# A change to a kernel

A Trainium2 kernel in raw Bass. Each change is traced through the code before it is run; then its result is given, and at the end why.

## The inputs

From the reference program:

~~~python
D_MODEL = 1024
BATCH = 1
SEQ = 256
DEPTH = 2
GRID_W = 64
CTX_LEN = 256
RET_HEADS = 4
RET_QK_HEAD = 128
RET_V_HEAD = 256
RET_QK_WIDTH = RET_HEADS * RET_QK_HEAD
RET_V_WIDTH = RET_HEADS * RET_V_HEAD
CONV_WIDTH = 1024
CONV_TAPS = 3
D_FF = 2816
CHUNK = 128
N_MOD = 9
ROPE_BASE = 10000.0
NORM_EPS = 1e-6
IN_SECTIONS = (RET_QK_WIDTH, RET_V_WIDTH, RET_QK_WIDTH, RET_V_WIDTH, CONV_WIDTH, CONV_WIDTH, CONV_WIDTH, D_MODEL, D_MODEL)
IN_WIDTH = 2 * RET_QK_WIDTH + 2 * RET_V_WIDTH + 3 * CONV_WIDTH + 2 * D_MODEL
KV_WIDTH = RET_QK_WIDTH + RET_V_WIDTH
kernel_name = "hybrid_retention_shortconv_macaron_dit"
_drawn_inputs = setup_inputs
def setup_inputs(seed: int = 0) -> dict:
    key = jax.random.key(seed)
    ks = jax.random.split(key, 20)
    def nrm(k, shape, scale=1.0):
        return jax.random.normal(k, shape, jnp.float32) * scale
    base_decay = jnp.log1p(-jnp.power(2.0, -5.0 - jnp.arange(RET_HEADS, dtype=jnp.float32)))
    return {
        "x": nrm(ks[0], (BATCH, SEQ, D_MODEL)),
        "c": nrm(ks[1], (BATCH, D_MODEL)),
        "ctx": nrm(ks[2], (BATCH, CTX_LEN, D_MODEL)),
        "c_ctx": nrm(ks[3], (D_MODEL,)),
        "norm_w": 1.0 + nrm(ks[4], (DEPTH, 3, D_MODEL), 0.05),
        "w_mod": nrm(ks[5], (DEPTH, D_MODEL, N_MOD * D_MODEL), 0.3 * D_MODEL ** -0.5),
        "b_mod": nrm(ks[6], (DEPTH, N_MOD * D_MODEL), 0.02),
        "ffn1_w_up": nrm(ks[7], (DEPTH, D_MODEL, 2 * D_FF), D_MODEL ** -0.5),
        "ffn1_w_down": nrm(ks[8], (DEPTH, D_FF, D_MODEL), D_FF ** -0.5),
        "w_in": nrm(ks[9], (DEPTH, D_MODEL, IN_WIDTH), D_MODEL ** -0.5),
        "ret_log_decay": base_decay[None, None, :] * (1.0 + nrm(ks[10], (DEPTH, 2, RET_HEADS), 0.05)),
        "conv_w": nrm(ks[11], (DEPTH, CONV_TAPS, CONV_WIDTH), CONV_TAPS ** -0.5),
        "w_ret_out": nrm(ks[12], (DEPTH, RET_V_WIDTH, D_MODEL), RET_V_WIDTH ** -0.5),
        "w_conv_out": nrm(ks[13], (DEPTH, CONV_WIDTH, D_MODEL), CONV_WIDTH ** -0.5),
        "w_out": nrm(ks[14], (DEPTH, D_MODEL, D_MODEL), D_MODEL ** -0.5),
        "ffn2_w_up": nrm(ks[15], (DEPTH, D_MODEL, 2 * D_FF), D_MODEL ** -0.5),
        "ffn2_w_down": nrm(ks[16], (DEPTH, D_FF, D_MODEL), D_FF ** -0.5),
        "final_norm_w": 1.0 + nrm(ks[17], (D_MODEL,), 0.05),
    }
def setup_inputs(seed=0):
    import zlib
    import numpy as np
    out = dict(_drawn_inputs(seed))
    spreads = {}
    factors = {'c_ctx': 3.007, 'norm_w': 2.982}
    for name, (base, spread) in spreads.items():
        noise = np.random.default_rng([zlib.crc32(name.encode()), seed]).standard_normal(out[name].shape)
        drawn = base * np.exp(spread * noise) if base else spread * noise
        out[name] = __import__('jax').numpy.asarray(drawn.astype(out[name].dtype))
    for name, factor in factors.items():
        out[name] = (out[name] * factor).astype(out[name].dtype)
    return out
~~~

## The kernel

This version passes the check below. Parts that the changes do not touch are left out, as marked.

~~~python
import math
from contextlib import ExitStack
import numpy as np
import concourse.bass as bass
from concourse import mybir
F32 = mybir.dt.float32
F32R = mybir.dt.float32r
ACT = mybir.ActivationFunctionType
ALU = mybir.AluOpType
AXX = mybir.AxisListType.X
P = 128
D = 1024
# ... lines 13 to 15 left out
DEPTH = 2
HEADS, DK, DV = 4, 128, 256
FF = 2816
# ... lines 19 to 22 left out
UW = 1024
SLOTS = 6
LEAD = 3
SECTIONS = 9
# ... lines 27 to 58 left out
HALF = 256
# ... lines 60 to 64 left out
        self.bank, self.use = bank, use
class Stage:
    def __init__(self, kind, layer, T, which=0):
        self.kind, self.layer, self.T, self.which = kind, layer, T, which
# ... lines 69 to 101 left out
def plan():
    p = Plan()
    def stage(kind, layer, T, units, operands=0, which=0):
        s = Stage(kind, layer, T, which)
        s.u, s.n, s.o = p.u, units, p.o
        s.pr, s.gt, s.hc, s.mix, s.score, s.ov, s.on, s.hh = p.pr, p.gt, p.hc, p.mix, p.score, p.ov, p.on, p.hh
# ... lines 108 to 122 left out
    for layer in range(DEPTH):
        last = layer == DEPTH - 1
# ... lines 125 to 161 left out
        after = p.stages[at + 1] if at + 1 < len(p.stages) else None
# ... lines 163 to 169 left out
        elif s.kind in ("up", "k"):
# ... lines 171 to 221 left out
        elif s.kind in ("conv", "gates"):
# ... lines 223 to 234 left out
        elif s.kind in ("down", "out"):
# ... lines 236 to 283 left out
def build(nc, x, c, ctx_in, c_ctx, norm_w, w_mod, b_mod, up1, down1, w_in, log_decay, conv_w,
# ... lines 285 to 296 left out
    XN = place("XN", [P, KT, 2, 512], F32, cursor[0])
    Y = place("Y", [P, KT, 2, 512], F32R)
# ... lines 299 to 321 left out
    XROWS = place("XROWS", [P, 4, D], F32, zone + 65536)
# ... lines 323 to 327 left out
    SQOUT = [place(f"SQOUT{t}", [P, D], F32, zone + 90112 + 4096 * t) for t in range(2)]
# ... lines 329 to 332 left out
    RAWP, LOP, HIP = [[place(f"{n}{i}", [P, KT, 2 * P], dt, cursor[0] + 4 * UW * (SLOTS * m + 2 * i)) for i in range(2)]
# ... lines 334 to 336 left out
    TMP = place("TMP", [P, 4, 512])
# ... lines 338 to 349 left out
    MODS = place("MODS", [P, DEPTH * SECTIONS, 2, KT])
    AMUL = place("AMUL", [P, 2, KT])
    GATE = place("GATE", [P, 2, KT])
    SC = place("SC", [P, 2, KT])
    SS4 = place("SS4", [P, 4])
    LG = place("LG", [P, DEPTH * 2 * HEADS])
# ... lines 356 to 360 left out
    with es:
        B = [es.enter_context(nc.psum_tensor(f"bank{i}", [P, 512], F32)) for i in range(8)]
        def sem(name):
            return es.enter_context(nc.semaphore(name))
        raw_landed = [sem(f"raw_landed{s}") for s in range(SLOTS + 5)]
        mod_landed = [sem(f"mod_landed{s}") for s in range(2)]
        drained = [sem(f"drained{b}") for b in range(8)]
        wm_landed = [sem(f"wm_landed{b}") for b in range(16)]
        c_landed, vec_landed, keep_landed, lg_landed, mixc_landed = (
            sem("c_landed"), sem("vec_landed"), sem("keep_landed"), sem("lg_landed"), sem("mixc_landed"))
        x_landed = [sem("x_landed"), sem("ctx_landed")]
        gate_done, half_copied, taken = sem("gate_done"), sem("half_copied"), sem("taken")
        gates_set, gate_rows, final_landed = sem("gates_set"), sem("gate_rows"), sem("final_landed")
        ht_turned, row_done, xrow_done, xsq_done, ssb_done = (
            sem("ht_turned"), sem("row_done"), sem("xrow_done"), sem("xsq_done"), sem("ssb_done"))
        xroot_done, xinv_done, xn_left, xn_right, xn_turned, scaled, dense = (
            sem("xroot_done"), sem("xinv_done"), sem("xn_left"), sem("xn_right"), sem("xn_turned"), sem("scaled"),
            sem("dense"))
        hi_done, lo_done, unit_done, half_done, tail_added, high_added = (
            sem("hi_done"), sem("lo_done"), sem("unit_done"), sem("half_done"), sem("tail_added"), sem("high_added"))
        prod_done, ophi_done, oplo_done, mix_done = (
            sem("prod_done"), sem("ophi_done"), sem("oplo_done"), sem("mix_done"))
        sq_done, sqsum_done, ss_done, rb_done = (
            sem("sq_done"), sem("sqsum_done"), sem("ss_done"), sem("rb_done"))
        y_done, yhi_done, ylo_done, amul_done, gate_set = (
            sem("y_done"), sem("yhi_done"), sem("ylo_done"), sem("amul_done"), sem("gate_set"))
        rot_landed = [sem("k_swapped"), sem("q_swapped")]
        rope_part, rope_done = sem("rope_part"), sem("rope_done")
        kq_hi, kq_lo = sem("kq_hi"), sem("kq_lo")
        v_hi, v_lo, p_hi, p_lo = sem("v_hi"), sem("v_lo"), sem("p_hi"), sem("p_lo")
        exp_done, dec_part, dec_done = sem("exp_done"), sem("dec_part"), sem("dec_done")
        score_done, ov_done, osq_done, osum_done, on_done = (
            sem("score_done"), sem("ov_done"), sem("osq_done"), sem("osum_done"), sem("on_done"))
        hss_done, hrb_done = sem("hss_done"), sem("hrb_done")
        half_row_done, half_scaled, half_base_done = (
            sem("half_row_done"), sem("half_scaled"), sem("half_base_done"))
        mod_step, mod_fin, mod_spread, mods_ready = (
            sem("mod_step"), sem("mod_fin"), sem("mod_spread"), sem("mods_ready"))
        mod_summed = sem("mod_summed")
        small_set, vec_turned, x_turned = (
            sem("small_set"), sem("vec_turned"), sem("x_turned"))
        c_turned, sc_wide, wm_used, cols_done, mods0_done = (
            sem("c_turned"), sem("sc_wide"), sem("wm_used"), sem("cols_done"), sem("mods0_done"))
        x_summed, ctx_summed, x_rooted, x_inverse, diag_done, rb0_done = (
# ... lines 405 to 411 stand in the diff
        left_done, right_done, out_stored = sem("left_done"), sem("right_done"), sem("out_stored")
        block = es.enter_context(nc.Block())
        UP, DOWN = (up1, up2), (down1, down2)
        last_u = pl.u
        def spare(tensor, j, n):
            return tensor[:, j:j + n, :, HALF:2 * HALF]
        def strip(slot, raw=False):
            home = (S if raw else Z) if slot < SLOTS + 4 else (XN if raw else Y)
# ... lines 420 to 449 left out
        TCOLS = (slice(0, P), slice(P, 2 * P))
        HCOLS = (slice(0, HALF), slice(HALF, 2 * HALF))
# ... lines 452 to 474 left out
        def _(sp):
            def load(u, src):
                slot = pl.slot[u]
                if u in pl.spreads:
                    sp.wait_ge(mod_fin, 8 * (pl.spreads[u] - 1))
                    for j in range(1, 4):
                        for q in range(4):
                            sp.dma_start(MRQ[32 * q:32 * q + 32, j, :], MRQ[32 * (q ^ j):32 * (q ^ j) + 32, 0, :]
                                         ).then_inc(mod_spread, 16)
                if pl.prior[u] is not None:
                    sp.wait_ge(unit_done, pl.prior[u] + 1)
# ... lines 486 to 488 left out
                else:
                    dst = dst.rearrange("p c a n -> p (c a) n")
                    if src.shape[1] == KT:
                        for e in range(2):
                            sp.dma_start(dst[:, :, e * P:(e + 1) * P], src.rearrange("p (b e) n -> p b e n", e=2)[:, :, e, :]
# ... lines 494 to 496 left out
                sp.dma_start(dst, src).then_inc(raw_landed[slot], 16)
# ... lines 498 to 500 left out
            for t, src in enumerate((x[0], ctx_in[0])):
                sp.dma_start(XROWS[:, 2 * t:2 * t + 2, :], src.rearrange("(t p) d -> p t d", p=P)
                             ).then_inc(x_landed[t], 16)
                if t == 0:
                    sp.dma_start(CK[:], keep_in).then_inc(keep_landed, 16)
            for s in stages:
                if s.kind == "ada":
                    up_s, wu = follows(s), UP[0][0]
                    def load_mod(b):
                        g, sec, k0 = b // 4, 1 - b % 4 // 2, 4 * (b % 2)
# ... lines 511 to 525 stand in the diff
                        load(s.u + cc, block_of(w, 0, KT, (cc // 2) * P + (cc % 2) * FF))
                elif s.rows:
                    w = (w_out[s.layer] if s.kind == "out" else DOWN[s.which][s.layer])
                    for cc in range(s.n):
                        load(s.u + cc, w.rearrange("(k p) n -> p k n", p=P)[:, cc:cc + 1, :])
                elif s.kind == "down":
                    w = DOWN[s.which][s.layer]
# ... lines 533 to 535 left out
                elif s.kind in ("k", "q", "g", "out", "conv", "gates"):
# ... lines 537 to 541 left out
                    if s.kind == "conv":
                        r = stages[stages.index(s) - 2]
                        sp.wait_ge(ov_done, r.ov + r.nO * HEADS)
                    for cc in range(s.n):
                        if s.wide and s.kind == "conv" and cc == 12:
                            sp.wait_ge(gates_set, 2)
                            sp.wait_ge(ov_done, pl.ov)
                            for i in range(2):
                                sp.dma_start(MODACC[0:1, i, :], MR[:, KT * i:KT * i + KT]).then_inc(gate_rows, 16)
                            sp.dma_start(final_row, final_w.partition_broadcast(P).rearrange("p (j n) -> p j n", n=HALF)
                                         ).then_inc(final_landed, 16)
                        if s.wide and s.kind == "gates" and cc < 7:
                            sp.wait_ge(gate_rows, 32 + 16 * cc)
                            n = 2 ** cc
                            sp.dma_start(MODACC[n:2 * n, :, :], MODACC[0:n, :, :]).then_inc(gate_rows, 16)
# ... lines 557 to 563 left out
                elif s.kind == "final":
                    for t in range(2):
                        sp.wait_ge(left_done, t + 1)
                        sp.dma_start(out[0, t * P:(t + 1) * P, 0:512], TMP[:, 2 * t, :]).then_inc(out_stored, 16)
                    sp.wait_ge(out_stored, 64)
        @block.tensor
        def _(pe):
# ... lines 571 to 576 left out
            def wide_unit(u, bank, X, cols, operands):
                pe.wait_ge(hi_done, u + 1)
# ... lines 579 to 582 left out
                pe.wait_ge(lo_done, u + 1)
# ... lines 584 to 586 left out
            def unit(s, cc, acc, X, k0=0, nk=KT, first=True, end=True, operands=None):
# ... lines 588 to 592 left out
                pe.wait_ge(lo_done, u + 1)
# ... lines 594 to 621 left out
            def first_four(s, after_out, between):
                for cc in range(3):
                    bank_wait(pe, s.acc[cc])
                pe.wait_ge(lo_done, s.u + 3)
                for h, cols in enumerate(HCOLS):
# ... lines 627 to 633 left out
                    if h == 0:
                        bank_wait(pe, s.acc[3])
                        pe.wait_ge(lo_done, s.u + 4)
# ... lines 637 to 642 left out
            def last_half(s, tail, X, h, cols):
                acc = s.half_acc[h][0]
                bank_wait(pe, acc)
                for part, u in enumerate(tail):
                    nk = min(KT, JF - KT * part)
                    pe.wait_ge(hi_done, u + 1)
# ... lines 649 to 651 left out
                    pe.wait_ge(lo_done, u + 1)
# ... lines 653 to 685 left out
            def row_stage(s, X, operands, between=None):
                last = s.n - 5
                for k in range(last):
                    pe.wait_ge(lo_done, s.u + k + 1)
# ... lines 690 to 695 left out
                for i in range(4):
# ... lines 697 to 699 left out
                    for k in range(last, s.n):
                        if i == 0:
                            pe.wait_ge(lo_done, s.u + k + 1)
# ... lines 703 to 718 left out
            def row_units(s, t, between=None):
                if t == 0:
                    for cc in range(4):
                        bank_wait(pe, s.acc[cc])
                        pe.wait_ge(lo_done, s.u + cc + 1)
# ... lines 724 to 740 left out
            def keep_clock(n, bank=6):
                for _ in range(n):
                    mm(B[bank][:, 0:P], ONES[:], ONES[:], start=True, stop=True)
            def sumsq(s, h):
                bank_wait(pe, follows(s).ss_acc[h])
                pe.wait_ge(sqsum_done, last_add(s, h))
                cols = HCOLS[h]
                mm(B[4][:, 0:HALF], ONES[:], SQACC[:, cols], start=True, stop=True).then_inc(ss_done, 1)
            pe.wait_ge(small_set, 1)
            keep_clock(16, 3)
# ... lines 751 to 754 left out
            keep_clock(6, 3)
            for s in stages:
                T = s.T
                if s.kind == "ada":
                    up_s = follows(s)
                    def modulation(b):
                        g, sec = b // 4, 1 - b % 4 // 2
                        acc = s.rows[g]
                        if b % 4 == 0:
                            bank_wait(pe, acc)
                        pe.wait_ge(wm_landed[b], 16)
                        for kk in range(4):
                            ins = mm(B[acc.bank][32 * kk:32 * kk + 32, 0:GROUP], SCW[:, 4 * (b % 2) + kk, sec, :],
                                     WM[b][:, kk, :], start=(b % 4 == 0), stop=(b % 4 == 3),
                                     tile_position=(0, 32 * kk))
                        ins.then_inc(wm_used, 1)
                    def columns(g):
                        acc = s.cols_acc[g]
                        bank_wait(pe, acc)
                        drain_wait(pe, s.rows[g])
                        for m in range(2):
# ... lines 776 to 793 stand in the diff
                        for cc in units:
# ... lines 795 to 802 stand in the diff
                    for half in range(2):
                        pe.wait_ge(x_landed[half], 16)
                        for k in range(KT):
                            if half == 0:
                                bank_wait(pe, s.turn[k])
                            for t in range(2 * half, 2 * half + 2):
                                ins = nc.tensor.transpose(B[s.turn[k].bank][:, t * P:(t + 1) * P],
                                                          XROWS[:, t, k * P:(k + 1) * P], ident)
                            if half == 1:
                                ins.then_inc(x_turned, 1)
                    bank_wait(pe, s.vec_acc)
                    pe.wait_ge(vec_landed, 16 * 5)
                    for g in range(2):
# ... lines 816 to 830 stand in the diff
                    keep_clock(6, s.turn[7].bank)
# ... lines 832 to 839 stand in the diff
                        columns(g + 1)
                        high_low(2 * g + 1, four)
                        low_high(2 * g + 1, four)
                    high_high(KT - 2, four)
                    high_low(KT - 2, four)
                    low_high(KT - 2, four)
                    for cc in range(4):
                        high_high(KT - 1, (cc,))
                        high_low(KT - 1, (cc,))
                        low_high(KT - 1, (cc,))
                elif s.kind in ("up", "k"):
# ... lines 851 to 858 left out
                    for cc in range(4, s.n):
                        unit(s, cc, s.acc[cc], Y)
                elif s.kind == "q":
                    for cc in range(4):
                        unit(s, cc, s.acc[cc], Y)
                elif s.kind == "v":
                    for cc in range(8):
                        half, kp = cc // 4, cc % 4
                        u = s.u + cc
                        pe.wait_ge(lo_done, u + 1)
                        for kk in range(2):
                            k = 2 * kp + kk
                            for tt in range(4):
                                if k == 0:
                                    bank_wait(pe, s.acc[4 * half + tt])
                                for a, w in ((0, 0), (0, 1), (1, 0)):
                                    ins = mm(B[s.acc[4 * half + tt].bank][:], Y[:, k, a, tt * P:(tt + 1) * P],
# ... lines 876 to 967 left out
                elif s.kind in ("down", "out"):
# ... lines 969 to 980 left out
                    for h, cols in enumerate(HCOLS):
                        for i, u in enumerate(tail):
# ... lines 983 to 987 left out
                            if h == 0:
                                pe.wait_ge(lo_done, u + 1)
# ... lines 990 to 999 left out
        def _(act):
            A = nc.scalar.activation
            split_at = [0]
            def split_upto(u):
                while split_at[0] <= min(u, last_u - 1):
# ... lines 1005 to 1007 left out
                    A(weights(v, 0), raw_weights(v), ACT.Copy).then_inc(hi_done, 1)
# ... lines 1009 to 1019 left out
            def square(s, n, h, acc):
# ... lines 1021 to 1031 left out
                else:
                    if n > 2:
                        act.wait_ge(sqsum_done, s.add[n - 2, None])
                    dst = TMP[:, n % 2, cols]
                A(dst, H[:, n, cols], ACT.Square).then_inc(sq_done, 1)
# ... lines 1037 to 1040 left out
            def y_hi(s, h, ks):
                cols = HCOLS[h]
                which = 2 * s.which if s.kind == "up" else 1
                shift = MODS[:, SECTIONS * s.layer + 3 * which, h, :]
                for k in ks:
                    act.wait_ge(y_done, KT * s.halves[h] + k + 1)
                    A(Y[:, k, 0, cols], TMP[:, k % 4, cols], ACT.Identity, bias=shift[:, k:k + 1]).then_inc(yhi_done, 1)
# ... lines 1048 to 1050 left out
            def first_upper(s, cc, dst):
                act.wait_ge(left_units, 3 * s.border + cc + 1)
                A(dst[:, HCOLS[0]], B[s.acc[cc].bank][:, HALF:2 * HALF], ACT.Copy).then_inc(first_copied, 1)
                act.wait_ge(unit_done, s.u + cc + 1)
                A(dst[:, HCOLS[1]], B[s.second[cc].bank][:, HALF:2 * HALF], ACT.Copy).then_inc(first_copied, 1)
# ... lines 1056 to 1061 left out
            def row_square(r, t, c):
# ... lines 1063 to 1066 left out
                A(halves2(CV[:]), xrow(t, c), ACT.Square, accum_out=SS4[:, 2 * t + c:2 * t + c + 1]).then_inc(xsq_done, 1)
            def row_base(r, t):
                act.wait_ge(xsq_done, 4 * r + 2 * t + 1)
                A(SSB[:, t:t + 1], SS4[:, 2 * t:2 * t + 1], ACT.Identity, bias=EPST[:, 0:1], scale=1.0 / D).then_inc(ssb_done, 1)
            def row_root(r, t):
                act.wait_ge(xsq_done, 4 * r + 2 * t + 2)
                act.wait_ge(ssb_done, 2 * r + t + 1)
                A(RT4[:, t:t + 1], SS4[:, 2 * t + 1:2 * t + 2], ACT.Sqrt, bias=SSB[:, t:t + 1], scale=1.0 / D
# ... lines 1075 to 1080 left out
            def y_rows(s, t, ks):
                for k in ks:
                    act.wait_ge(y_done, KT * s.halves[t] + k + 1)
                    A(Y[:, k, 0, TCOLS[t]], TMP[:, k % 4, 0:P], ACT.Copy).then_inc(yhi_done, 1)
# ... lines 1085 to 1103 left out
                act.dma_start(CROWS[r:r + KT, :], src.rearrange("(r p) -> r p", p=P)).then_inc(c_landed, 16)
            for g, parts in enumerate((
                    ((b_mod[0], 0), (norm_w.rearrange("l i d -> (l i d)"), 72), (final_w, 120)),
                    ((b_mod[1], 0), (conv_w.rearrange("l i d -> (l i d)"), 72)))):
# ... lines 1108 to 1126 stand in the diff
                    def rows_out(g):
                        acc = s.rows[g]
                        act.wait_ge(wm_used, 4 * g + 4)
# ... lines 1130 to 1140 stand in the diff
                    def y0(*ks):
# ... lines 1142 to 1163 stand in the diff
                    if s.joint:
                        A(RT4[:, 3:4], EPST[:, 0:1], ACT.Silu)
                        split_upto(s.u + 4)
# ... lines 1167 to 1172 stand in the diff
                            upper_half(s, cc, TMP[:, o % 2, HALF:2 * HALF])
                            if j > 0:
                                operand_hi(s, o - 1, Z, product=s.pr + j)
                            drain_wait(act, s.acc[cc])
# ... lines 1177 to 1224 left out
                elif s.rows:
# ... lines 1226 to 1228 left out
                    for t in range(2):
# ... lines 1230 to 1234 left out
                        else:
                            for e in range(2):
                                act.wait_ge(xrow_done, 8 + e)
                                act.wait_ge(xsq_done, 7 + e)
                                A(CV[:, 0:HALF], xrow(1, 1)[:, e, :], ACT.Square, accum_out=SSQ[:, e:e + 1]).then_inc(xsq_done, 1)
# ... lines 1240 to 1295 left out
                elif s.kind == "v":
                    act.wait_ge(mixc_landed, 16 * (s.layer + 1))
                    act.wait_ge(lg_landed, 16)
# ... lines 1299 to 1465 left out
        def _(dve):
# ... lines 1467 to 1531 left out
            def norm_scale(s):
                which = 2 * s.which if s.kind == "up" else 1
# ... lines 1534 to 1545 left out
            def norm(s, h, before=None):
                which = 2 * s.which if s.kind == "up" else 1
                shift = section(s.layer, 3 * which)
                cols, y = HCOLS[h], KT * s.halves[h]
                def y_lo(k):
                    dve.wait_ge(yhi_done, y + k + 1)
                    V_.scalar_tensor_tensor(Y[:, k, 1, cols], TMP[:, k % 4, cols], shift[:, h, k:k + 1],
                                            Y[:, k, 0, cols].bitcast(F32), ALU.add, ALU.subtract).then_inc(ylo_done, 1)
                for k in range(KT):
                    if k >= 4:
                        dve.wait_ge(ylo_done, y + k - 3)
                    V_.scalar_tensor_tensor(TMP[:, k % 4, cols], H[:, k, cols], AMUL[:, h, k:k + 1], RB[:, cols],
                                            ALU.mult, ALU.mult).then_inc(y_done, 1)
# ... lines 1559 to 1568 left out
            def set_gate(s):
# ... lines 1570 to 1572 left out
                V_.tensor_scalar(GATE[:], section(s.layer, sec), factor, None, ALU.mult).then_inc(gate_set, 1)
# ... lines 1574 to 1603 left out
            def row_residual(s, r, t, c):
# ... lines 1605 to 1610 left out
                V_.tensor_tensor(part, halves2(B[acc.bank][:]), gate_row(r, c), ALU.mult).then_inc(drained[acc.bank], 1)
                drain_wait(dve, acc)
                V_.tensor_tensor(xrow(t, c), part, xrow(t, c), ALU.add).then_inc(xrow_done, 1)
            def last_residual(s, e):
                part, x = PARTS[:, 1, :, HALF:2 * HALF], xrow(1, 1)
                if e == 0:
                    dve.wait_ge(half_row_done, 1)
                    V_.tensor_tensor(part, halves2(B[s.acc[3].bank][:]), gate_row(1, 1), ALU.mult).then_inc(half_scaled, 1)
                    dve.wait_ge(half_scaled, 1)
                    V_.tensor_tensor(x, part, x, ALU.add).then_inc(xrow_done, 1)
                else:
# ... lines 1622 to 1626 left out
                    V_.tensor_tensor(x[:, 1, :], part[:, 1, :], x[:, 1, :], ALU.add).then_inc(xrow_done, 1)
# ... lines 1628 to 1630 left out
            def xn_rows(t):
# ... lines 1632 to 1634 left out
                V_.tensor_scalar(halves2(SQACC[:]), xrow(t, 0), RT4[:, t:t + 1], None, ALU.mult).then_inc(xn_left, 1)
# ... lines 1636 to 1658 left out
            def merge(s, cc, src, dst=None):
                dve.wait_ge(half_copied, s.hc + cc + 1)
                acc = s.acc[cc]
                V_.tensor_tensor(src if dst is None else dst, B[acc.bank][:, 0:HALF], src, ALU.add
# ... lines 1663 to 1678 left out
            for sec in range(2):
                V_.tensor_copy(SCW[:, :, sec, 2 * sec:2 * sec + 2], SC[:].rearrange("p c k -> p k c")).then_inc(sc_wide, 1)
            for s in stages:
                T, cols = s.T, s.cols
                if s.kind == "ada":
                    def mods0(g):
                        acc = s.cols_acc[g]
                        dve.wait_ge(cols_done, g + 1)
                        drain_wait(dve, s.vec_acc)
                        bias = VT[:, VT_BMOD[0]:VT_BMOD[0] + 2 * KT].rearrange("p (s k) -> p s k", s=2)[:, :, 2 * g:2 * g + 2]
                        total = B[acc.bank][:, 0:8].rearrange("p (m s c) -> p s c m", s=2, c=2)
                        for sec in (1, 0):
                            ins = V_.tensor_tensor(MODS[:, sec, :, 2 * g:2 * g + 2], total[:, sec, :, :],
                                                   bias[:, sec:sec + 1, :].broadcast_to([P, 2, 2]), ALU.add)
                            if sec:
                                ins.then_inc(scale_set, 1)
                        ins.then_inc(drained[acc.bank], 1)
                        dve.wait_ge(scale_set, g + 1)
                        drain_wait(dve, acc)
# ... lines 1698 to 1714 stand in the diff
                            dve.wait_ge(xn_done, k + 1)
                            if k >= 4:
                                dve.wait_ge(y0_lo, k - 3)
                            for h, cs in enumerate(HCOLS):
                                V_.tensor_scalar(TMP[:, k % 4, cs], XN[:, k, 1, cs], AMUL[:, h, k:k + 1],
# ... lines 1720 to 1726 stand in the diff
                    def xn(*ks):
                        for k in ks:
# ... lines 1729 to 1736 stand in the diff
                            V_.tensor_copy(H[:, k, :], B[s.turn[k].bank][:]).then_inc(drained[s.turn[k].bank], 1)
                    h_copy(2)
                    dve.wait_ge(x_rooted, 1)
                    V_.reciprocal(RT4[:], RT4[:]).then_inc(x_inverse, 1)
                    dve.wait_ge(x_inverse, 1)
                    for t in range(4):
                        V_.tensor_scalar(DIAG[:, t * P:(t + 1) * P], CK[:, CK_ID:CK_ID + P], RT4[:, t:t + 1], None,
                                         ALU.mult).then_inc(diag_done, 1)
                    dve.wait_ge(vec_turned, 2)
                    V_.tensor_copy(VT[:, 0:248], B[6][:, 0:248]).then_inc(drained[6], 1)
                    h_copy(4)
# ... lines 1748 to 1767 stand in the diff
                    if s.joint:
                        split_upto(s.u + 4)
                    for cc in range(s.n):
                        u, o = s.u + cc, s.o + cc // 2
# ... lines 1772 to 1774 left out
                        elif s.wide:
# ... lines 1776 to 1780 left out
                            V_.tensor_tensor(TMP[:, 2 + o % 2, cols], TMP[:, 2 + o % 2, HALF:2 * HALF], TMP[:, o % 2, cols],
                                             ALU.mult).then_inc(prod_done, 1)
                        elif s.joint and cc % 2 == 0 and cc < 3:
                            merge_first(s, cc, TMP[:, o % 2, :])
                        elif s.joint and cc == 1:
# ... lines 1786 to 1789 left out
                            V_.tensor_tensor(TMP[:, 2 + o % 2, cols], TMP[:, 2 + o % 2, cols], TMP[:, o % 2, cols], ALU.mult
                                             ).then_inc(first_prod, 1)
                        elif cc % 2 == 1:
# ... lines 1793 to 1799 left out
                            V_.tensor_tensor(TMP[:, 2 + o % 2, cols], B[s.acc[cc].bank][:, cols], TMP[:, o % 2, cols],
                                             ALU.mult).then_inc(drained[s.acc[cc].bank], 1)
# ... lines 1802 to 1835 left out
                elif s.rows:
# ... lines 1837 to 1840 left out
                    for t in range(2):
                        for c in range(2 - t):
                            row_residual(s, 1, t, c)
                            dve.wait_ge(xrow_done, 4 + 2 * t + c + 1)
                            V_.tensor_tensor(halves2(TMP[:, 2 * t + c, :]), xrow(t, c), final_row[:, 2 * c:2 * c + 2, :],
                                             ALU.mult).then_inc(scaled, 1)
# ... lines 1847 to 2149 left out
~~~

## The check

Each version is built for the chip and then run in the instruction-level simulator with its race detector on. The run must end, and the outputs must be finite and agree with the reference within bounds. A version can fail by a data race, a semaphore race, a deadlock, NaN or inf, wrong values, a read of memory that it has not written, or a refusal by the build. The simulator fills memory that was never written with NaN and refuses most reads of bytes that still belong to an earlier tile.

## Change 1, to the kernel above

~~~diff
--- before.py
+++ after.py
@@ -405,7 +405,7 @@
             sem("x_summed"), sem("ctx_summed"), sem("x_rooted"), sem("x_inverse"), sem("diag_done"), sem("rb0_done"))
         xn_done, full_done, y0_hi, y0_lo, scale_set = (
             sem("xn_done"), sem("full_done"), sem("y0_hi"), sem("y0_lo"), sem("scale_set"))
-        pair_hi_done, pair_lo_done = sem("pair_hi_done"), sem("pair_lo_done")
+        pair_hi_done, pair_lo_done, y0_right = sem("pair_hi_done"), sem("pair_lo_done"), sem("y0_right")
         left_units, first_copied, first_gate, first_prod, keys_copied = (
             sem("left_units"), sem("first_copied"), sem("first_gate"), sem("first_prod"), sem("keys_copied"))
         pair_landed = [[sem(f"pair_landed{i}{g}") for g in range(4)] for i in range(2)]
@@ -511,15 +511,18 @@
                         w = w_mod[0].rearrange("(k p) n -> p k n", p=P)
                         sp.dma_start(WM[b][:], w[:, k0:k0 + 4, sec * D + g * GROUP:sec * D + (g + 1) * GROUP]
                                      ).then_inc(wm_landed[b], 16)
-                    def load_pair(i, g):
+                    def load_pair(i, ks):
                         v = wu.rearrange("(k p) n -> p k n", p=P)
-                        sp.dma_start(RAWP[i][:, 2 * g:2 * g + 2, :], v[:, 2 * g:2 * g + 2, i * FF:i * FF + 2 * P]
-                                     ).then_inc(pair_landed[i][g], 16)
+                        sp.dma_start(RAWP[i][:, ks, :], v[:, ks, i * FF:i * FF + 2 * P]).then_inc(pair_landed[i][ks.start // 2], 16)
                     for g in range(4):
                         for b in range(4 * g, 4 * g + 4):
                             load_mod(b)
-                        for i in range(2):
-                            load_pair(i, g)
+                        if g < 2:
+                            for i in range(2):
+                                load_pair(i, slice(g, g + 1))
+                        if g:
+                            for i in range(2):
+                                load_pair(i, slice(2 * g, 2 * g + 2))
                 elif s.kind == "up":
                     w = UP[s.which][s.layer]
                     for cc in range(0 if s.halves else 4, s.n):
@@ -776,18 +779,22 @@
                             ins = mm(B[acc.bank][:, 4 * m:4 * m + 4], ADAROWS[:, g % 2, m * P:(m + 1) * P],
                                      CK[:, CK_COMB:CK_COMB + 4], start=True, stop=True)
                         ins.then_inc(cols_done, 1)
-                    def pair_ready(done, last, g, i):
-                        if g < 3:
-                            pe.wait_ge(done, 2 * g + i + 1)
+                    def pair_ready(done, last, k, i):
+                        if k < 2:
+                            pe.wait_ge(done, 2 * k + i + 1)
+                        elif k < 6:
+                            pe.wait_ge(done, k + 2 + i + 1)
                         else:
                             pe.wait_ge(last, 2 * i + 2)
                     def high_high(k, units):
-                        pe.wait_ge(y0_hi, 2 * k + 2)
+                        pe.wait_ge(y0_hi, 2 * k + 1)
+                        if k == 0:
+                            pe.wait_ge(y0_right, 1)
                         for cc in units:
                             if k == 0:
                                 bank_wait(pe, up_s.acc[cc])
-                            if k % 2 == 0:
-                                pair_ready(pair_hi_done, hi_done, k // 2, cc % 2)
+                            if k % 2 == 0 or k == 1:
+                                pair_ready(pair_hi_done, hi_done, k, cc % 2)
                             mm(B[cc][:], wblock(cc, 0, k), Y[:, k, 0, :], start=(k == 0), stop=False)
                     def high_low(k, units):
                         pe.wait_ge(y0_lo, k + 1)
@@ -795,8 +802,8 @@
                             mm(B[cc][:], wblock(cc, 0, k), Y[:, k, 1, :], start=False, stop=False)
                     def low_high(k, units):
                         for cc in units:
-                            if k % 2 == 0:
-                                pair_ready(pair_lo_done, lo_done, k // 2, cc % 2)
+                            if k % 2 == 0 or k == 1:
+                                pair_ready(pair_lo_done, lo_done, k, cc % 2)
                             ins = mm(B[cc][:], wblock(cc, 1, k), Y[:, k, 0, :], start=False, stop=(k == KT - 1))
                             if k == KT - 1:
                                 ins.then_inc(unit_done, 1)
@@ -816,15 +823,14 @@
                         n = P if g == 0 else 120
                         nc.tensor.transpose(B[6][:, g * P:g * P + n], VROWS[0:n, g, :], ident[0:n, 0:n]
                                             ).then_inc(vec_turned, 1)
+                    pe.wait_ge(sc_wide, 2)
+                    modulation(0)
+                    modulation(1)
                     bank_wait(pe, s.rb_acc)
                     pe.wait_ge(diag_done, 4)
                     mm(B[s.rb_acc.bank][:], ONES[:], DIAG[:], start=True, stop=True).then_inc(rb0_done, 1)
-                    pe.wait_ge(sc_wide, 2)
-                    modulation(0)
-                    modulation(1)
                     modulation(2)
                     drain_wait(pe, s.turn[7])
-                    keep_clock(2, s.turn[7].bank)
                     modulation(3)
                     keep_clock(2, s.turn[7].bank)
                     columns(0)
@@ -832,8 +838,12 @@
                     four = (0, 2, 1, 3)
                     for g in range(3):
                         high_high(2 * g, four)
-                        high_low(2 * g, four)
-                        low_high(2 * g, four)
+                        if g == 0:
+                            low_high(0, four)
+                            high_low(0, four)
+                        else:
+                            high_low(2 * g, four)
+                            low_high(2 * g, four)
                         for b in range(4 * g + 4, 4 * g + 8):
                             modulation(b)
                         high_high(2 * g + 1, four)
@@ -1108,19 +1118,14 @@
                 for src, r in parts:
                     rows = src.rearrange("(r p) -> r p", p=P)
                     act.dma_start(VROWS[r:r + rows.shape[0], g, :], rows).then_inc(vec_landed, 16)
-            lg = log_decay.rearrange("l d h -> (l d h)")
-            act.dma_start(LG[:], lg.partition_broadcast(P)).then_inc(lg_landed, 16)
             act.wait_ge(small_set, 2)
             A(RT4[:, 0:1], EPST[:, 0:1], ACT.Silu)
             act.wait_ge(c_turned, 1)
             A(SC[:].rearrange("p c k -> p (c k)"), B[6][:, 0:2 * KT], ACT.Silu).then_inc(drained[6], 1)
             A(RT4[:, 1:2], EPST[:, 0:1], ACT.Sqrt)
             act.wait_ge(x_landed[0], 16)
-            for t in range(3):
-                if t == 2:
-                    act.wait_ge(x_landed[1], 16)
-                    act.wait_ge(x_summed, 1)
-                A(SQOUT[t % 2][:], XROWS[:, t, :], ACT.Square, accum_out=SS4[:, t:t + 1]).then_inc(x_summed, 1)
+            for t in range(2):
+                A(SQOUT[t][:], XROWS[:, t, :], ACT.Square, accum_out=SS4[:, t:t + 1]).then_inc(x_summed, 1)
             for s in stages:
                 T, cols = s.T, s.cols
                 if s.kind == "ada":
@@ -1130,11 +1135,10 @@
                         if g >= 2:
                             act.wait_ge(cols_done, g - 1)
                         A(ADAROWS[:, g % 2, :], B[acc.bank][:, 0:GROUP], ACT.Copy).then_inc(drained[acc.bank], 1)
-                    def pair_hi(i, g):
-                        ks = slice(2 * g, 2 * g + 2)
-                        act.wait_ge(pair_landed[i][g], 16)
+                    def pair_hi(i, ks):
+                        act.wait_ge(pair_landed[i][ks.start // 2], 32 if ks.start == 1 else 16)
                         ins = A(HIP[i][:, ks, :], RAWP[i][:, ks, :], ACT.Copy)
-                        if g < 3:
+                        if ks.start < 6:
                             ins.then_inc(pair_hi_done, 1)
                         else:
                             ins.then_inc(hi_done, 2)
@@ -1142,22 +1146,26 @@
                         for k in ks:
                             act.wait_ge(mods0_done, k // 2 + 1)
                             act.wait_ge(xn_done, k + 1)
-                            for h, cs in enumerate(HCOLS):
+                            for h, cs in enumerate(HCOLS[:1] if k == 0 else HCOLS):
                                 A(Y[:, k, 0, cs], XN[:, k, 1, cs], ACT.Identity, bias=MODS[:, 0, h, k:k + 1],
                                   scale=AMUL[:, h, k:k + 1]).then_inc(y0_hi, 1)
                     def h_copy(*ks):
                         for k in ks:
                             act.wait_ge(x_turned, k + 1)
                             A(H[:, k, :], B[s.turn[k].bank][:], ACT.Copy).then_inc(drained[s.turn[k].bank], 1)
-                    act.wait_ge(x_summed, 3)
-                    act.wait_ge(ctx_summed, 1)
+                    act.wait_ge(x_summed, 2)
+                    act.wait_ge(ctx_summed, 2)
                     A(RT4[:], SS4[:], ACT.Sqrt, bias=EPST[:, 0:1], scale=1.0 / D).then_inc(x_rooted, 1)
-                    h_copy(0, 3, 1, 7, 5, 6)
+                    h_copy(3, 0, 1, 7, 5, 6)
                     for g in range(4):
                         rows_out(g)
-                        pair_hi(0, g)
-                        pair_hi(1, g)
+                        pairs = slice(2 * g, 2 * g + 2) if g else slice(0, 1)
+                        pair_hi(0, pairs)
+                        pair_hi(1, pairs)
                         y0(2 * g, 2 * g + 1)
+                        if g == 0:
+                            pair_hi(0, slice(1, 2))
+                            pair_hi(1, slice(1, 2))
                     split_at[0] = 4
                     split_upto(4)
                 elif s.kind == "up":
@@ -1167,6 +1175,9 @@
                     for cc in range(s.n):
                         j, o = cc // 2, s.o + cc // 2
                         step(s.u + cc)
+                        if cc == 8 and s.layer == 0 and s.which == 0:
+                            lg = log_decay.rearrange("l d h -> (l d h)")
+                            act.dma_start(LG[:], lg.partition_broadcast(P)).then_inc(lg_landed, 16)
                         if cc % 2 == 0 and s.wide:
                             if j > 1:
                                 act.wait_ge(gate_done, s.gt + j - 1)
@@ -1698,17 +1709,24 @@
                         w = VT[:, VT_NORM + 2 * g:VT_NORM + 2 * g + 2].rearrange("p (c m) -> p c m", c=1).broadcast_to([P, 2, 2])
                         V_.scalar_tensor_tensor(AMUL[:, :, 2 * g:2 * g + 2], MODS[:, 1, :, 2 * g:2 * g + 2], 1.0, w,
                                                 ALU.add, ALU.mult).then_inc(mods0_done, 1)
-                    def pair_lo(i, g):
-                        ks = slice(2 * g, 2 * g + 2)
-                        if g < 3:
-                            dve.wait_ge(pair_hi_done, 2 * g + i + 1)
+                    def pair_lo(i, ks):
+                        k = ks.start
+                        if k < 2:
+                            dve.wait_ge(pair_hi_done, 2 * k + i + 1)
+                        elif k < 6:
+                            dve.wait_ge(pair_hi_done, k + 2 + i + 1)
                         else:
                             dve.wait_ge(hi_done, 2 * i + 2)
                         ins = V_.tensor_tensor(LOP[i][:, ks, :], RAWP[i][:, ks, :], HIP[i][:, ks, :].bitcast(F32), ALU.subtract)
-                        if g < 3:
+                        if k < 6:
                             ins.then_inc(pair_lo_done, 1)
                         else:
                             ins.then_inc(lo_done, 2)
+                    def y0_right_half():
+                        dve.wait_ge(mods0_done, 1)
+                        dve.wait_ge(xn_done, 1)
+                        V_.tensor_scalar(Y[:, 0, 0, HCOLS[1]], XN[:, 0, 1, HCOLS[1]], AMUL[:, 1, 0:1], MODS[:, 0, 1, 0:1],
+                                         ALU.mult, ALU.add).then_inc(y0_right, 1)
                     def y0_full(*ks):
                         for k in ks:
                             dve.wait_ge(mods0_done, k // 2 + 1)
@@ -1720,7 +1738,9 @@
                                                  MODS[:, 0, h, k:k + 1], ALU.mult, ALU.add).then_inc(full_done, 1)
                     def y0_low(*ks):
                         for k in ks:
-                            dve.wait_ge(y0_hi, 2 * k + 2)
+                            dve.wait_ge(y0_hi, 2 * k + 1)
+                            if k == 0:
+                                dve.wait_ge(y0_right, 1)
                             dve.wait_ge(full_done, 2 * k + 2)
                             V_.tensor_tensor(Y[:, k, 1, :], TMP[:, k % 4, :], Y[:, k, 0, :].bitcast(F32), ALU.subtract
                                              ).then_inc(y0_lo, 1)
@@ -1729,8 +1749,9 @@
                             drain_wait(dve, s.turn[k])
                             V_.tensor_tensor(XN[:, k, 1, :], H[:, k, :], RB[:], ALU.mult).then_inc(xn_done, 1)
                     dve.wait_ge(x_landed[1], 16)
-                    V_.scalar_tensor_tensor(TMP[:, 0:2, :].rearrange("p a n -> p (a n)"), XROWS[:, 3, :], 1.0, XROWS[:, 3, :],
-                                            ALU.mult, ALU.mult, accum_out=SS4[:, 3:4]).then_inc(ctx_summed, 1)
+                    for t in (2, 3):
+                        V_.scalar_tensor_tensor(TMP[:, 2 * t - 4:2 * t - 2, :].rearrange("p a n -> p (a n)"), XROWS[:, t, :], 1.0,
+                                                XROWS[:, t, :], ALU.mult, ALU.mult, accum_out=SS4[:, t:t + 1]).then_inc(ctx_summed, 1)
                     def h_copy(*ks):
                         for k in ks:
                             dve.wait_ge(x_turned, k + 1)
@@ -1748,20 +1769,29 @@
                     dve.wait_ge(rb0_done, 1)
                     V_.tensor_copy(RB[:], B[s.rb_acc.bank][:]).then_inc(drained[s.rb_acc.bank], 1)
                     drain_wait(dve, s.rb_acc)
-                    xn(0, 1, 2, 3, 4, 5)
-                    for g in range(4):
+                    xn(0, 1)
+                    mods0(0)
+                    y0_right_half()
+                    y0_full(0)
+                    pair_lo(0, slice(0, 1))
+                    pair_lo(1, slice(0, 1))
+                    y0_low(0)
+                    y0_full(1)
+                    y0_low(1)
+                    xn(2, 3)
+                    pair_lo(0, slice(1, 2))
+                    pair_lo(1, slice(1, 2))
+                    for g in range(1, 4):
+                        pairs = slice(2 * g, 2 * g + 2)
                         mods0(g)
                         y0_full(2 * g)
-                        if g:
-                            pair_lo(0, g)
+                        pair_lo(0, pairs)
                         y0_low(2 * g)
-                        if not g:
-                            pair_lo(0, g)
-                        pair_lo(1, g)
+                        pair_lo(1, pairs)
                         y0_full(2 * g + 1)
                         y0_low(2 * g + 1)
-                        if not g:
-                            xn(6, 7)
+                        if g < 3:
+                            xn(2 * g + 2, 2 * g + 3)
                     split_at[0] = 4
                     split_upto(4)
                 elif s.kind == "up":
~~~

### Trace

1. The diff, hunk by hunk.
- Semaphores: `y0_right` is added.
- SP: `load_pair(i, ks)` now takes a k slice and signals `pair_landed[i][ks.start // 2]`. The old first pair of k blocks is split into k 0 (sent after g=0's mods) and k 1 (sent after g=1's mods).
- PE helpers: `pair_ready` takes k. `high_high` waits for `y0_hi` 2k+1, and at k=0 also for `y0_right`. `low_high` also checks k=1.
- PE order: `modulation(0)` and `modulation(1)` go ahead of the RB matmul, one `keep_clock` is removed, and at g=0 `low_high` precedes `high_low`.
- ACT: the LG load moves to `cc == 8` of the first up stage. ACT squares rows 0 and 1 only. `pair_hi` takes a slice, `y0` at k=0 makes the left half only, and the `h_copy` order changes.
- DVE: squares rows 2 and 3 into TMP and SS4. `pair_lo` takes a slice, `y0_right_half` is new, and the main order changes.

2. Pair-count constants. ACT increments `pair_hi_done` in the order (i0,k0)=1, (i1,k0)=2, (i0,k1)=3, (i1,k1)=4, (k2)=5 and 6, (k4)=7 and 8. The waits are `2 * k + i + 1` for k<2, giving 1, 2, 3, 4, and `k + 2 + i + 1`, giving 5, 6 at k=2 and 7, 8 at k=4. k=6 uses `hi_done`, 2 then 4, matching `2 * i + 2`. DVE issues `pair_lo` in the same order, so `pair_lo_done` matches too. The engine side of these counts closes.

3. `y0_hi`. At k=0 one increment is made, and each later k makes two: after k=0 it is 1, after k=3 it is 7, after k=7 it is 15. The waits `2 * k + 1` give 1, 7, 15. The missing right half is written by `V_.tensor_scalar(Y[:, 0, 0, HCOLS[1]], ...)`, which increments `y0_right`. Both PE's `high_high(0)` and DVE's `y0_low(0)` wait for it. Its operands are SBUF, and its scalars AMUL and MODS are guarded by `dve.wait_ge(mods0_done, 1)`, XN by `xn_done` 1. This closes.

4. Squares. DVE writes `TMP[:, 0:2]` at t=2 and `TMP[:, 2:4]` at t=3, with sums to `SS4[:, 2:3]` and `SS4[:, 3:4]`. The source is guarded by `dve.wait_ge(x_landed[1], 16)`, a single DMA covering both rows. ACT's square root waits for `x_summed` 2 and `ctx_summed` 2, so all four columns are present. DVE later waits for `x_rooted` before it reuses TMP in `y0_full`. The two ACT squares use distinct SQOUT tiles, so the removed self-wait is not needed.

5. Can the new order deadlock? PE: vector transposes, `modulation(0)` and `(1)`, RB, `modulation(2)` and `(3)`, `columns(0)`. DVE reaches DIAG after `x_rooted`, which needs no modulation; SCW was written before the stage loop. ACT's `h_copy` needs only `x_turned`, issued earlier on PE. The bank numbers of `rb_acc` and `rows[0]` are in left-out plan lines, so a sharing of bank cannot be tested.
Later: ACT `rows_out(0)`, pair k0, then `y0(0, 1)` after DVE's `xn(0, 1)` and `mods0(0)`. DVE's `y0_low(1)` needs `y0_hi` 3, which needs no later DVE work. ACT then makes pair k1 and `rows_out(1)` waits for `wm_used` 8. PE reaches `modulation(7)` after k=0's products, whose inputs are `y0_lo` 1 and `pair_lo_done` 2. `high_high(1)` needs `pair_hi_done` 3 and 4, which ACT produces without it. For g=1, `xn(4, 5)` precedes ACT's `y0(4, 5)` need of `xn_done` 5 and 6; g=2 supplies 7 and 8. No cycle appears.

6. PE accumulation. At k=0 `high_high` starts all four banks, then `low_high(0)` and `high_low(0)` add. The stop flag in `low_high` is at k=7 only, and for that block the old order is kept. The swap is harmless.

7. LG. The DMA now starts in the first layer's up stage, long before the v stage's `act.wait_ge(lg_landed, 16)`. The issue is on ACT and precedes that wait in ACT's own program, so it cannot block. LG has its own placed tile among those printed. One increment of 16 remains the only one printed.

8. `pair_landed`. SP for g=0 issues `load_pair(i, slice(0, 1))`; `ks.start // 2` is 0. For g=1 it issues `load_pair(i, slice(1, 2))`; `1 // 2` is also 0. So `pair_landed[i][0]` receives 16 from each of two DMAs. The other indices are 1, 2 and 3, once each, from starts 2, 4 and 6.
ACT waits `32 if ks.start == 1 else 16`. Is the wait for 16 tied to the first DMA? That requires the second DMA to be issued only after the wait, or the first DMA to complete wholly before the second contributes.

9. Test of that. Between the two issues SP runs `load_mod(4)` to `load_mod(7)`; the printed body of `load_mod` has DMAs and no wait on ACT, `pair_landed` or `pair_hi_done`. Both DMAs can therefore be in flight together. They come from the same SP queue, but the Trainium skill's DMA page states that completion is not FIFO per issuing engine. It also names this shape: with two DMAs in flight on one semaphore, a wait for the first's count can pass on the second's early engine completions. The second DMA, or a mixture of 8 from each, can raise `pair_landed[0][0]` to 16.

10. Consequence. ACT would execute `A(HIP[i][:, 0:1, :], RAWP[i][:, 0:1, :])` while the k=0 block is partly absent. The wait for 32 is sound, since it is the total. The intervening four mod loads make the bad timing unlikely, but nothing orders the increments. In the unchanged code each `pair_landed[i][g]` had exactly one DMA, and `wm_landed[b]` and both `x_landed` also get one each. Totals such as `vec_landed` 16*5 wait for every DMA. `gate_rows` issues each next DMA only after `32 + 16 * cc`. None of those has a partial count with another DMA outstanding, so this shape is new.

11. Remaining place: later xn work. `xn(6, 7)` now comes in g=2, ahead of `mods0(3)`, and H is copied by then under `drain_wait(dve, s.turn[k])`. TMP reuse at k≥4 still waits for `y0_lo` k-3. These close.

12. Weighing. Counts, operands and orders visible elsewhere hold. The fault is the shared `pair_landed[i][0]`: the wait for 16 can be met by either of two unordered DMA increments, on both i=0 and i=1, at the first pair conversion. The values would probably come out right in an ordinary timing, so the detector is what would report it, as a semaphore race, with the data race on RAWP as its possible effect. The forecast is a semaphore race; the remaining doubt is whether the detector treats same-queue DMAs as ordered.

Verdict before the run: it fails with a semaphore race (chance of passing: 22 in 100).

### Result

The version failed with a semaphore race.

~~~text
SemaphoreRace: Activation (I-12948) waits for semaphore $236 pair_landed00 >= 16, which can be met by SP (I-165) (incremented it to 16) and also by SP (I-171) (incremented it to 32): on hardware the wait may pass after either.
~~~

## Trying a fix

Step 8 found this fault and step 9 tested it: semaphore $236 `pair_landed00` takes SP's I-165 (to 16) and I-171 (to 32), and Activation's I-12948 waits for 16. The k 1 block needs its own semaphore for each `i`, so both loads stay in flight.

~~~diff
--- before.py
+++ after.py
@@ -409,5 +409,5 @@
         left_units, first_copied, first_gate, first_prod, keys_copied = (
             sem("left_units"), sem("first_copied"), sem("first_gate"), sem("first_prod"), sem("keys_copied"))
-        pair_landed = [[sem(f"pair_landed{i}{g}") for g in range(4)] for i in range(2)]
+        pair_landed = [[sem(f"pair_landed{i}{g}") for g in range(5)] for i in range(2)]
         left_done, right_done, out_stored = sem("left_done"), sem("right_done"), sem("out_stored")
         block = es.enter_context(nc.Block())
@@ -514,5 +514,6 @@
                     def load_pair(i, ks):
                         v = wu.rearrange("(k p) n -> p k n", p=P)
-                        sp.dma_start(RAWP[i][:, ks, :], v[:, ks, i * FF:i * FF + 2 * P]).then_inc(pair_landed[i][ks.start // 2], 16)
+                        sp.dma_start(RAWP[i][:, ks, :], v[:, ks, i * FF:i * FF + 2 * P]
+                                     ).then_inc(pair_landed[i][ks.start // 2 + min(ks.start, 1)], 16)
                     for g in range(4):
                         for b in range(4 * g, 4 * g + 4):
@@ -1137,5 +1138,5 @@
                         A(ADAROWS[:, g % 2, :], B[acc.bank][:, 0:GROUP], ACT.Copy).then_inc(drained[acc.bank], 1)
                     def pair_hi(i, ks):
-                        act.wait_ge(pair_landed[i][ks.start // 2], 32 if ks.start == 1 else 16)
+                        act.wait_ge(pair_landed[i][ks.start // 2 + min(ks.start, 1)], 16)
                         ins = A(HIP[i][:, ks, :], RAWP[i][:, ks, :], ACT.Copy)
                         if ks.start < 6:
~~~

Starts 0, 1, 2, 4 and 6 map to indices 0 to 4, so each semaphore gets one DMA of 16 and each wait counts all of it. Two more semaphores are needed; `pair_landed00` is the 137th created in the printed list and has number 236, which puts the last at 248, below 256. The block's own needs and an uncovered fault in the new order, such as bank sharing between `rb_acc` and `rows[0]`, remain as risks. A pass is likely. Chance of passing: 77 in 100.

The patched version passed the check.

The run confirms that one semaphore for each of the five starts removes the race and that the two added semaphores fit the build. The patch cures the fault: both loads can still be in flight, and nothing of the change is given up. The printed lines show no other place to mend. The run does not prove each hunk of the change alone, and the patched version was not run on a chip.

## Why change 1 failed

The deciding rule comes from the Trainium skill's DMA page: completion is not FIFO per issuing engine, and two DMAs in flight on one semaphore let a wait for a partial count pass early. Before the change each `pair_landed[i][g]` had a single `load_pair`, so 16 meant that this load had landed. On a chip the values can be wrong: the page reports stale data observed on trn2 in one test program with this sharing.

The trace in hindsight. The forecast was right, and steps 8 and 9 decided it. The message settles the doubt in step 12 for this case: the detector does not take the increments of these two DMAs on one semaphore as ordered, although both are issued from the same queue. Step 5 left the banks of `rb_acc` and `rows[0]` open because the plan lines are left out; the patched version keeps that order and passed, so the check raised no objection there. Step 10's "make the bad timing unlikely" is a guess that no run tested.

To carry over. When one DMA load is split into several, recompute the semaphore index for every piece, and check that each increment which a wait for a partial count does not count is ordered after that wait, or after the increments that the wait counts.
